# A change to a kernel

A Trainium2 kernel in Tile. Each change is traced through the code before it is run; then its result is given, and at the end why.

## The inputs

From the reference program:

~~~python
D_MODEL = 1024
BATCH = 1
SEQ = 128
DEPTH = 2
DEC_BATCH = 1
DEC_SEQ = 1024
PAST_LEN = 128
GRID_W = 64
N_EVEN = (DEPTH + 1) // 2
N_ODD = DEPTH // 2
EPS = 1e-6
HEAD_DIM = 64
A_Q_HEADS = 8
A_KV_HEADS = 2
A_GROUPS = A_Q_HEADS // A_KV_HEADS
WINDOW = 128
BLOCK = 128
ROPE_BASE = 10000.0
NEG_INF = -1e30
B_HEADS = 4
B_DK = 64
B_DV = 128
GLA_RANK = 16
GLA_NORMALIZER = 16.0
GLA_CHUNK = 64
A_WIDTH = A_Q_HEADS * HEAD_DIM
B_WIDTH = B_HEADS * B_DV
MIX_WIDTH = A_WIDTH + B_WIDTH
SIZES_EVEN = (A_Q_HEADS * HEAD_DIM, A_KV_HEADS * HEAD_DIM, A_KV_HEADS * HEAD_DIM,
              B_HEADS * B_DK, B_HEADS * B_DK, B_HEADS * B_DV, B_HEADS * B_DV, 2 * GLA_RANK)
P_EVEN = sum(SIZES_EVEN)
D_RNN = D_MODEL
LRU_BLOCK_W = 256
LRU_BLOCKS = D_RNN // LRU_BLOCK_W
CONV_W = 4
LRU_C = 8.0
D_FF = ((8 * D_MODEL + 3 * 256 - 1) // (3 * 256)) * 256
kernel_name = 'hybrid_diffusion_prefix_step'
~~~

The reference program's inputs, by name, type and shape:

~~~text
x_prompt: float32 [1, 128, 1024]
x_sample: float32 [1, 1024, 1024]
c: float32 [1, 1024]
cache_k: float32 [1, 1, 128, 2, 64]
cache_v: float32 [1, 1, 128, 2, 64]
state_gla: float32 [1, 1, 2, 4, 64, 128]
state_lru: float32 [1, 1, 2, 1024]
c_ctx: float32 [1024]
w_ada: float32 [2, 1024, 6144]
b_ada: float32 [2, 6144]
norm_mix: float32 [2, 1024]
norm_ffn: float32 [2, 1024]
w_in_even: float32 [1, 1024, 2336]
attn_sink: float32 [1, 8]
w_alpha: float32 [1, 2, 16, 256]
b_alpha: float32 [1, 2, 256]
gla_gain: float32 [1, 512]
w_out_even: float32 [1, 1024, 1024]
w_in_odd: float32 [1, 1024, 2048]
conv_w: float32 [1, 4, 1024]
conv_b: float32 [1, 1024]
w_gate_a: float32 [1, 2, 4, 256, 256]
b_gate_a: float32 [1, 2, 1024]
w_gate_x: float32 [1, 2, 4, 256, 256]
b_gate_x: float32 [1, 2, 1024]
lru_lambda: float32 [1, 2, 1024]
w_out_odd: float32 [1, 1024, 1024]
w_ffn_in: float32 [2, 1024, 5632]
w_ffn_out: float32 [2, 2816, 1024]
norm_final: float32 [1024]
~~~

## The kernel

This version passes the check below. Parts that the changes do not touch are left out, as marked.

~~~python
import contextlib
import functools
import numpy as np
import concourse.bass as bass
from concourse import mybir
F32 = mybir.dt.float32
F32R = mybir.dt.float32r
BF16 = mybir.dt.bfloat16
U8 = mybir.dt.uint8
AF = mybir.ActivationFunctionType
ALU = mybir.AluOpType
D = 1024
TC = 128
TL = 1024
T = TC + TL
CW = 384
NCH = T // CW
SB = T // 2
HW = SB // 2
HQ = HW // 2
U = T
NU = 34
DFF = 2816
NFF = DFF // 128
EPS = 1e-6
C_BADA = 0
C_NMIX = 96
C_NFFN = 112
C_NFIN = 128
C_CONVW = 136
C_CONVB = 168
C_BGA = 176
C_BGX = 192
C_LAM = 208
C_H0 = 224
C_GAIN = 240
C_BALPHA = 244
C_SINK = 248
NCOL = 256
def body(tc, A):
    nc = tc.nc
    ve, sc, pe, gp, sy = nc.vector, nc.scalar, nc.tensor, nc.gpsimd, nc.sync
    def f_(ap):
        return ap.bitcast(F32)
    with contextlib.ExitStack() as ctx:
        st = ctx.enter_context(tc.tile_pool(name="st", bufs=1))
        pu = ctx.enter_context(tc.tile_pool(name="pu", bufs=1))
        pw = ctx.enter_context(tc.tile_pool(name="pw", bufs=2))
        pt = ctx.enter_context(tc.tile_pool(name="pt", bufs=5))
        pm = ctx.enter_context(tc.tile_pool(name="pm", bufs=4, space=bass.MemoryType.PSUM))
        dr = ctx.enter_context(tc.tile_pool(name="dr", bufs=1, space=bass.MemoryType.DRAM))
        cols = st.tile([128, NCOL], F32, name="cols")
        mods = st.tile([128, 192], F32, name="mods")
        trash = st.tile([128, D], BF16, name="trash")
        ones = st.tile([128, 128], F32, name="ones")
        ident = st.tile([128, 128], F32, name="ident")
        epst = st.tile([128, 1], F32, name="epst")
        sct = st.tile([128, 8, 2], F32, name="sct")
        small = st.tile([128, 128], F32, name="small")
        stl = st.tile([128, 16], F32, name="stl")
        mq = st.tile([128, 2, 128], U8, name="mq")
        dls = st.tile([128, 36], F32, name="dls")
        dls0 = st.tile([128, 36], F32, name="dls0")
        pair = {}
        def up(i, dt=F32):
            pair[i] = pu.tile([128, 2 * U], dt, tag=f"u{i}", name=f"u{i}", bufs=1)
            return pair[i]
        def us(i, dt=F32):
            if i in (0, 32):
                return up(i, dt)[:, :U]
            if i in (1, 33):
                return pair[i - 1][:, U:]
            return pu.tile([128, U], dt, tag=f"u{i}", name=f"u{i}", bufs=1)
        def tmp(n=CW):
            t = pt.tile([128, CW], F32, name="t")
            return t[:, :n]
        wide = [0, 8]
        def mmps():
            if wide[0]:
                wide[0] = wide[0] % 8 + 1
                if wide[0] > 3 and wide[0] <= wide[1]:
                    return aux(*(("X", 2), ("X", 2), ("S", 2), ("S", 2), ("O", 1))[wide[0] - 4])
                if wide[0] > wide[1]:
                    wide[0] = 1
            return pm.tile([128, 512], F32, name="mm", bufs=3)
        def tmpa(n=CW):
            t = pt.tile([128, CW], F32, name="ta", bufs=3)
            return t[:, :n]
        def aux(tag="S", bufs=2):
            return pm.tile([128, 512], F32, name=tag, bufs=bufs)
        def uc(i, dt=F32):
            return pu.tile([128, D], dt, tag=f"c{i}", name=f"c{i}", bufs=1)
        wext = []
        wpos = [0]
        def wtile():
            if wext:
                wpos[0] = (wpos[0] + 1) % (4 + len(wext))
                if wpos[0] >= 4:
                    i = wext[wpos[0] - 4]
                    return uc(i - 100, F32R) if i >= 100 else us(i, F32R)[:, :D]
            return pw.tile([128, D], F32R, name="w", bufs=4)
        wcopy = [sc.copy]
        def wload(ap, n=D, slots=None, he=None):
            raw = pw.tile([128, D], F32, name="raw", bufs=3)
            sy.dma_start(out=raw[:, :n], in_=ap)
            if slots:
                hi, lo = us(slots[0], F32R), us(slots[1], F32R)
            else:
                hi, lo = wtile(), wtile()
            (he or wcopy[0])(hi[:, :n], raw[:, :n])
            gp.tensor_tensor(out=lo[:, :n], in0=raw[:, :n], in1=f_(hi[:, :n]), op=ALU.subtract)
            return hi, lo
        def split(hi, lo, src, e=None):
            sc.copy(hi, src)
            return (e or ve).tensor_tensor(out=lo, in0=src, in1=f_(hi), op=ALU.subtract)
        def mm3(ps, wh, wl, hh, hl, first, last):
            pe.matmul(ps, wh, hh, start=first, stop=False)
            pe.matmul(ps, wh, hl, start=False, stop=False)
            pe.matmul(ps, wl, hh, start=False, stop=last)
        def segs(a, w):
            return [(0, 128, 0), (128, w, 1)] if a == 0 else [(0, w, 1)]
        def mod(l, j, cond, k, n=1):
            i = ((l * 6 + j) * 2 + cond) * 8 + k
            return mods[:, i:i + n]
        def ch(c):
            return slice(c * CW, (c + 1) * CW)
# ... lines 127 to 132 left out
        X = [us(16 + k) for k in range(8)]
        def load_x(c):
            for k in range(8):
                sy.dma_start(out=X[k][:, ch(c)], in_=A["xT"][k, :, ch(c)])
# ... lines 137 to 145 left out
        def ada_pe(u):
            raw = us(8 + u)
            sy.dma_start(out=raw[:, :D], in_=A["w_ada0"][u])
            ps = aux("X", 2)
            for k in range(8):
                pe.matmul(ps[:, 0:2], raw[:, k * 128:(k + 1) * 128], sct[:, k], start=k == 0, stop=k == 7)
            ve.tensor_scalar(mods[:, u:u + 9:8], ps[:, 0:2], cols[:, C_BADA + u:C_BADA + u + 1], None, op0=ALU.add)
        adas = []
        def ada_unit(l, j, k, raw=None):
            if raw is None:
                raw = us(adas[0]) if adas else pw.tile([128, D], F32, name="raw", bufs=3)
            raw = raw[:, :D]
            sy.dma_start(out=raw, in_=A["w_ada"][l, j, k])
            b = cols[:, C_BADA + l * 48 + j * 8 + k:C_BADA + l * 48 + j * 8 + k + 1]
            for cond in range(2):
                ve.tensor_tensor_reduce(trash, raw, cb[cond], 1.0, b, ALU.mult, ALU.add,
                                        accum_out=mod(l, j, cond, k))
        def ada_fin(l, j):
            n0 = (C_NMIX if j == 1 else C_NFFN) + l * 8
            for cond in range(2):
                m = mod(l, j, cond, 0, 8)
                ve.scalar_tensor_tensor(m, m, 1.0, cols[:, n0:n0 + 8], op0=ALU.add, op1=ALU.mult)
        adaq = []
        def ada_step(n=1):
            for _ in range(n):
                if adaq:
                    f, a = adaq.pop(0)
                    f(*a)
        for l in range(2):
            for j in range(6):
                if l == 0 and j < 2:
                    continue
                for k in range(8):
                    adaq.append((ada_unit, (l, j, k)))
                if j in (1, 4):
                    adaq.append((ada_fin, (l, j)))
        def rstd_r(sq, n, tag, w=CW, keep="r"):
            ps = aux(tag) if tag else mmps()
            m = w // 3
            for b in range(3):
                pe.matmul(ps[0:m, CW + b:CW + b + 1], sq[:, b * m:(b + 1) * m], ones[:, 0:1], start=True, stop=True)
            r = pt.tile([128, 4], F32, name=keep, bufs=3)[0:m, :3]
            sc.activation(out=r, in_=ps[0:m, CW:CW + 3], func=AF.Sqrt, scale=1.0 / n, bias=epst[0:m, 0:1])
            ve.reciprocal(r, r)
            return r, ps
        def rstd_b(r, ps, w=CW):
            m = w // 3
            for b in range(3):
                pe.matmul(ps[:, b * m:(b + 1) * m], r[:, b:b + 1].to_broadcast([m, 128]), ident[0:m, 0:m],
                          start=True, stop=True)
            return ps[:, :w]
        def sumsq(X, a, w, out=None):
            accs = []
            for e, k0 in ((gp, 0), (ve, 4)) if w < CW else ((ve, 0), (gp, 4)):
                acc = out if out is not None and k0 == 0 else tmp(w)
                accs.append(acc)
                sc.activation(out=acc, in_=X[k0][:, a:a + w], func=AF.Square)
                for k in range(k0 + 1, k0 + 4):
                    s = tmp(w)
                    sc.activation(out=s, in_=X[k][:, a:a + w], func=AF.Square)
                    e.tensor_tensor(out=acc, in0=acc, in1=s, op=ALU.add)
            acc = accs[0]
            ve.tensor_tensor(out=acc, in0=acc, in1=accs[1], op=ALU.add)
            return acc
        def rstd_of(X, a, w=CW):
            r, ps = rstd_r(sumsq(X, a, w), D, "S", w)
            sd = tmp(w)
            sc.copy(sd, rstd_b(r, ps, w))
            return sd
        def norm_k(l, which, X, H, c, k, rs, inplace=False):
            jsh = 0 if which == 0 else 3
            a = c * CW
            xn = X[k][:, ch(c)] if inplace else tmp()
            gp.tensor_tensor(out=xn, in0=X[k][:, ch(c)], in1=rs, op=ALU.mult)
            h = tmp()
            for s0, s1, cond in segs(a, CW):
                aa, sh = mod(l, jsh + 1, cond, k), mod(l, jsh, cond, k)
                sc.activation(out=H[0][k][:, a + s0:a + s1], in_=xn[:, s0:s1], func=AF.Identity, scale=aa, bias=sh)
                ve.tensor_scalar(h[:, s0:s1], xn[:, s0:s1], aa, sh, op0=ALU.mult, op1=ALU.add)
            ve.tensor_tensor(out=H[1][k][:, ch(c)], in0=h, in1=f_(H[0][k][:, ch(c)]), op=ALU.subtract)
        def norm(l, which, X, H, c, inplace=False, rs=None):
            if rs is None:
                rs = rstd_of(X, c * CW)
            for k in range(8):
                norm_k(l, which, X, H, c, k, rs, inplace)
        def hslots(s):
            return [us(i, F32R) for i in s[:8]], [us(i, F32R) for i in s[8:]]
        def projc(w, H, evict, c):
            hi, lo = w
            ps = mmps()
            for k in range(8):
                s = slice(k * 128, (k + 1) * 128)
                mm3(ps[:, :CW], hi[:, s], lo[:, s], H[0][k][:, ch(c)], H[1][k][:, ch(c)], k == 0, k == 7)
            evict(c, ps[:, :CW])
        def proj(w, H, evict):
            for c in range(NCH):
                projc(w, H, evict, c)
        def proj2(ws, H, evicts):
            for c in range(NCH):
                for w, ev in zip(ws, evicts):
                    projc(w, H, ev, c)
        def resid(l, j, X, n, a, w, ps):
            for s0, s1, cond in segs(a, w):
                x = X[n][:, a + s0:a + s1]
                ve.scalar_tensor_tensor(x, ps[:, s0:s1], mod(l, j, cond, n), x, op0=ALU.mult, op1=ALU.add)
        def outproj(wmain, nk, nper, mix, l, j, X, spans, pst=None):
            for n0 in range(0, 8, nper):
                hi, lo = wload(wmain[n0 // nper], nper * nk * 128)
                for n in range(n0, n0 + nper):
                    for a, w, o in spans:
                        ps = (pst or mmps)()
                        for i in range(nk):
                            s = slice(((n - n0) * nk + i) * 128, ((n - n0) * nk + i + 1) * 128)
                            mm3(ps[:, :w], hi[:, s], lo[:, s], mix[i][0][:, o:o + w], mix[i][1][:, o:o + w],
                                i == 0, i == nk - 1)
                        resid(l, j, X, n, a, w, ps)
        def outlast(ws, ms, l, j, X, spans, after, pst=None):
            for a, w, o in spans:
                for n in range(8):
# ... lines 265 to 267 left out
                    ps = (pst or mmps)()
                    for i, ((hi, lo), m) in enumerate(zip(ws, ms)):
                        mm3(ps[:, :w], hi[:, s], lo[:, s], m[0][:, o:o + w], m[1][:, o:o + w], i == 0, i == len(ws) - 1)
                    resid(l, j, X, n, a, w, ps)
                after(a, w)
            while queue:
                queue.pop(0)()
        CHS = [(c * CW, CW, c * CW) for c in range(NCH)]
        HCHS = [(h * HW, HW, h * HW) for h in range(4)]
        queue = []
        def spread(r, o):
            sc.copy(o, rstd_b(r, mmps(), HW))
            return o
        def operands(l, X, sb, tslots, stg, rs):
            T, S = [], {}
            def modulated(kt):
                sa = S[kt] = us(stg[kt % 2])
                for q in range(2):
                    k = kt + 4 * q
                    for i in range(2):
                        t0 = sb * SB + i * HW
                        (ve if q == 0 else gp).tensor_tensor(out=sa[:, q * SB + i * HW:q * SB + (i + 1) * HW],
                                                             in0=X[k][:, t0:t0 + HW], in1=rs[i], op=ALU.mult)
                    for s0, s1, cond in segs(sb * SB, SB):
                        h = sa[:, q * SB + s0:q * SB + s1]
# ... lines 293 to 297 left out
            def step(kt):
# ... lines 299 to 302 left out
                sa = S[kt]
                b11, b12, b21, b22 = (sa[:, i * HW:(i + 1) * HW] for i in range(4))
                o = slice(kt * HW, (kt + 1) * HW)
                def put(i, src):
                    sc.copy(T[i][0][:, o], src)
                    (gp if i in (0, 4, 5) else ve).tensor_tensor(out=T[i][1][:, o], in0=src, in1=f_(T[i][0][:, o]),
                                                                 op=ALU.subtract)
                put(0, b11)
                put(4, b21)
                put(5, b22)
                for i, x, y in ((2, b12, b11), (1, b22, 2), (6, b21, 1), (3, b22, b12)):
                    t = (tmp if i in (1, 6) else tmpa)(HW)
                    ve.tensor_tensor(out=t, in0=x, in1=ts[y] if isinstance(y, int) else y, op=ALU.subtract)
                    ts[i] = t
# ... lines 317 to 319 left out
        def lead(l, X, tslots, stg):
            acc, r, T = {}, {}, []
            def after(a, w):
                if a < SB:
                    acc[a] = sumsq(X, a, w)
            def rstd(a):
                r[a] = rstd_r(acc[a], D, None, HW, "rh")[0]
            def first():
                rstd(HW)
                t, _, step = operands(l, X, 0, tslots, stg, [spread(r[a], tmp(HW)) for a in (0, HW)])
                T.append(t)
                queue.extend(functools.partial(step, kt) for kt in range(1, 4))
                step(0)
            queue.extend([lambda: None] * 3 + [functools.partial(rstd, 0)] + [lambda: None] * 1 + [first])
            return T, after
        def ffn(l, X, T, tslots, stg, mslots, ext, bg, nada, mid, after, finish=None):
            G = 3
            M = {}
            def fin(f, T):
                M[f] = m_ = us(mslots[f % 4], F32R)
                M[f] = (m_[:, :SB], m_[:, SB:])
                raw = []
                for u in (f, NFF + f):
                    r = pw.tile([128, D], F32, name="raw", bufs=3)
                    sy.dma_start(out=r, in_=A["w_fi"][l, u])
                    raw.append(r)
                a11, a12, a21, a22 = (raw[i // 2][:, i % 2 * 512:i % 2 * 512 + 512] for i in range(4))
                s12, s34 = us(stg[0])[:, :D], us(stg[1])[:, :D]
                s1, s2, s3, s4 = s12[:, :512], s12[:, 512:], s34[:, :512], s34[:, 512:]
                ah, al = wtile(), wtile()
                sc.copy(ah, raw[0])
                gp.tensor_tensor(out=al, in0=raw[0], in1=f_(ah), op=ALU.subtract)
                ve.tensor_tensor(out=s1, in0=a21, in1=a22, op=ALU.add)
                ve.tensor_tensor(out=s2, in0=s1, in1=a11, op=ALU.subtract)
                s12h, s12l = wtile(), wtile()
                sc.copy(s12h, s12)
                ve.tensor_tensor(out=s12l, in0=s12, in1=f_(s12h), op=ALU.subtract)
                gp.tensor_tensor(out=s3, in0=a11, in1=a21, op=ALU.subtract)
                ve.tensor_tensor(out=s4, in0=a12, in1=s2, op=ALU.subtract)
                s34h, s34l = wtile(), wtile()
                sc.copy(s34h, s34)
                gp.tensor_tensor(out=s34l, in0=s34, in1=f_(s34h), op=ALU.subtract)
                a2 = wtile()
                sc.copy(a2[:, :512], a22)
                ve.tensor_tensor(out=a2[:, 512:], in0=a22, in1=f_(a2[:, :512]), op=ALU.subtract)
                def wp(t, i):
                    return [x[:, i * 512:(i + 1) * 512] for x in t]
                P = ((wp((ah, al), 0), 0), (wp((ah, al), 1), 4), (wp((s12h, s12l), 1), 1), (wp((s12h, s12l), 0), 2),
                     (wp((s34h, s34l), 0), 3), (wp((s34h, s34l), 1), 5), ((a2[:, :512], a2[:, 512:]), 6))
                def mms(ps, j, kt):
                    (wh, wl), i = P[j]
                    s, t = slice(kt * 128, (kt + 1) * 128), slice(kt * HW, (kt + 1) * HW)
                    mm3(ps, wh[:, s], wl[:, s], T[i][0][:, t], T[i][1][:, t], kt == 0, kt == 3)
                pss = {}
                if f == 0:
                    for j in range(7):
                        pss[j] = mmps()[:, :HW]
                    for kt in range(4):
                        for j in range(7):
                            mms(pss[j], j, kt)
                def add(o, x, j):
                    if j in pss:
                        ps = pss[j]
                    else:
                        ps = mmps()[:, :HW]
                        for kt in range(4):
                            mms(ps, j, kt)
                    if x is None:
                        sc.copy(o, ps)
                    else:
                        ve.tensor_tensor(out=o, in0=x, in1=ps, op=ALU.add)
                    return ps
                c11, u2, u4, c22 = tmpa(HW), tmp(HW), tmp(HW), tmpa(HW)
                add(u2, None, 0)
                add(c11, u2, 1)
                sc.activation(out=c11, in_=c11, func=AF.Silu)
                add(u2, u2, 2)
                add(u4, u2, 3)
                p7 = add(c22, u4, 4)
                ve.tensor_tensor(out=u2, in0=u2, in1=p7, op=ALU.add)
                add(u4, u4, 5)
                sc.activation(out=u4, in_=u4, func=AF.Silu)
                gp.tensor_tensor(out=c22, in0=c22, in1=u4, op=ALU.mult)
                split(M[f][0][:, HW:], M[f][1][:, HW:], c22)
                add(u2, u2, 6)
                gp.tensor_tensor(out=u2, in0=u2, in1=c11, op=ALU.mult)
                return split(M[f][0][:, :HW], M[f][1][:, :HW], u2)
            wext.extend(ext)
            wpos[0] = 3 if l == 0 else wpos[0] % 4
            for sb in range(2):
                rs, rt = [], us(bg)
                t0 = sb * SB
                spans = [(t0, HW, 0), (t0 + HW, HW, HW)]
                last = [spans[0]] + [(t0 + HW + i * HQ, HQ, HW + i * HQ) for i in range(2)]
                for f in range(NFF):
                    if f in (8, 11):
                        h = (1 - sb) * 2 + f // 11
                        rs.append(sumsq(X, h * HW, HW, rt[:, f // 11 * HW:(f // 11 + 1) * HW]))
                    if f in (10, 13):
                        r = rstd_r(rs[f // 13], D, None, HW, "rh")[0]
                    if f in (11, 14):
                        spread(r, rs[f // 13])
                    if f in (15, 18) and l == 1 and sb == 1:
                        finish(f // 18 * HW, HW, rs[f // 18])
                    ins = fin(f, T)
                    with tc.issue_after(ins.ins):
                        ada_step(nada[sb])
                    if f == 2:
                        outlast([wload(A["w_fo1"][l, i]) for i in range(2)], [M[0], M[1]], l, 5, X, spans, lambda a, w: None)
                    if f > 2 and f % G == 2:
                        g = f // G - 1
                        outproj(A["w_fo"][l, g], G, 2, [M[g * G + 2 + i] for i in range(G)], l, 5, X, spans)
                ws = [wload(A["w_fo1"][l, 2 + i]) for i in range(2)]
                if sb == 0:
                    T, pre, step = operands(l, X, 1, tslots, stg, rs)
                    pre(0)
                    pre(1)
                    queue.extend(functools.partial(step, kt) for kt in range(4))
                else:
                    mid(rt)
                outlast(ws, [M[NFF - 2 + i] for i in range(2)], l, 5, X, spans if l * sb == 0 else last, after)
            del wext[:]
            wpos[0] = 0
        d_vb = dr.tile([9, 128, 512], F32, name="d_vb")
        d_qa = dr.tile([4, 128, T], F32, name="d_qa")
        d_b = dr.tile([4, 128, T], F32, name="d_b")
        d_qk = dr.tile([4, 128, T], F32, name="d_qk")
        d_r = dr.tile([4, 128, T], F32, name="d_r")
        d_oa = dr.tile([4, 128, T], F32, name="d_oa")
        d_x = dr.tile([8, 128, T], F32, name="d_x")
        d_y = dr.tile([8, 128, T], F32, name="d_y")
        rs = rstd_of(X, 0)
        H = [[None] * 8, [None] * 8]
        for k in range(8):
            ada_unit(0, 1, k, us(k if k > 1 else 30 + k))
            ada_pe(k)
            for cond in range(2):
                m = mod(0, 1, cond, k)
                ve.scalar_tensor_tensor(m, m, 1.0, cols[:, C_NMIX + k:C_NMIX + k + 1], op0=ALU.add, op1=ALU.mult)
            H[0][k], H[1][k] = us(k, F32R), us(8 + k, F32R)
            norm_k(0, 0, X, H, 0, k, rs, inplace=True)
        W = [[[us(24 + (hf * 2 + q) * 2 + part, F32R) for part in range(2)] for q in range(2)] for hf in range(2)]
        for hf in range(2):
            if hf == 1:
                load_x(1)
            for q in range(2):
                wh, wl = W[hf][q]
                if hf == 0:
                    land = us(32 + q)
                    sy.dma_start(out=land[:, :1088], in_=A["w_etm"][hf, q])
                for i, s in enumerate((slice(0, 544), slice(544, 1088))):
                    if hf == 0:
                        raw = land[:, s]
                    else:
                        raw = pw.tile([128, D], F32, name="raw", bufs=3)[:, :544]
                        sy.dma_start(out=raw, in_=A["w_etm"][hf, q][:, s])
                    sc.copy(wh[:, s], raw)
                    gp.tensor_tensor(out=wl[:, s], in0=raw, in1=f_(wh[:, s]), op=ALU.subtract)
        load_x(2)
        lrs3 = us(32)[:, :288].rearrange("p (b n) -> p b n", b=9)
        for blk in range(9):
            if blk in (3, 6):
                norm(0, 0, X, H, blk // 3, inplace=True)
            bs = slice(blk * 128, (blk + 1) * 128)
            for hf in range(2):
# ... lines 485 to 505 left out
        RM = us(23)
        gp.memset(RM, 1.0)
        rm = RM.rearrange("p (c t) -> p c t", t=64)
        gp.memset(rm[0:64, :, 0:1], 0.0)
        gp.memset(rm[64:128, :, 63:64], 0.0)
        walp = us(22)[0:32, :512].rearrange("p (h n) -> p h n", h=4)
        sy.dma_start(out=walp, in_=A["w_alp"])
        def gla_pre(hd):
            et, bt = us(31), us(30)
            bal = cols[:, C_BALPHA + hd:C_BALPHA + hd + 1]
            for c in range(NCH):
                ps = aux()
                pe.matmul(ps[:, :CW], walp[:, hd], lrt[:, ch(c)], start=True, stop=True)
# ... lines 519 to 528 left out
        COS, SIN = us(16), us(17)
        sy.dma_start(out=COS[:, :TL], in_=A["rope"][0])
        sy.dma_start(out=SIN[:, :TL], in_=A["rope"][1])
        def rope(t):
            x = t[:, TC:T]
            r = us(19)[:, :TL]
            ve.stream_shuffle(r, x, [(i + 16) % 32 for i in range(32)])
            ve.tensor_tensor(out=x, in0=x, in1=COS[:, :TL], op=ALU.mult)
            gp.tensor_tensor(out=r, in0=r, in1=SIN[:, :TL], op=ALU.mult)
            ve.tensor_tensor(out=x, in0=x, in1=r, op=ALU.add)
        def ev_to(t):
            def ev(c, ps):
                sc.copy(t[:, ch(c)], ps)
            return ev
        KA, VST = us(18), us(20)
        proj(wload(A["w_ef"][4]), H, ev_to(KA))
        sy.dma_start(out=A["o_ck"], in_=KA[:, :TC])
        rope(KA)
        proj(wload(A["w_ef"][5]), H, ev_to(VST))
        sy.dma_start(out=A["o_cv"], in_=VST[:, :TC])
        ada_step(1)
        KK = [[us(24 + g * 2 + part, F32R) for part in range(2)] for g in range(2)]
        VA = [us(28, F32R), us(29, F32R)]
        SM = us(30, F32R)
# ... lines 553 to 556 left out
        def va(part, blk):
            if blk == 9:
                return SM[:, part * 128:part * 128 + 128]
            return VA[part][:, blk * 128:(blk + 1) * 128]
        def kkc(g, part):
            o = 256 + (g * 2 + part) * 128
            return SM[:, o:o + 128]
# ... lines 564 to 569 left out
        def kstack(src, dst_hi, dst_lo, g):
            p = slice(g * 64, g * 64 + 64)
            for q in range(2):
                sc.copy(dst_hi[q * 64:q * 64 + 64], src[p])
            for q in range(2):
                ve.tensor_tensor(out=dst_lo[q * 64:q * 64 + 64], in0=src[p], in1=f_(dst_hi[p]), op=ALU.subtract)
# ... lines 576 to 579 left out
        for j in range(4):
            q = us(21 + j % 2)
            proj(wload(A["w_ef"][j]), H, ev_to(q))
            rope(q)
            sy.dma_start(out=d_qa[j], in_=q)
            ada_step(4)
        nsink = small[:, 0:8]
        sink = cols[:, C_SINK:C_SINK + 8]
# ... lines 588 to 591 left out
        def attention(b):
# ... lines 593 to 620 left out
            for g in range(2):
                i0 = 16 + ((b + 1) % 2) * 48 + g * 24
                mx, ssum, es, negm, den = (small[:, i0 + 4 * n:i0 + 4 * n + 4] for n in range(5))
                PU = [us(18 + 2 * g + n) for n in range(2)]
                P = [PU[i // 2][:, (i % 2) * 512:(i % 2) * 512 + w] for i in range(4)]
# ... lines 626 to 686 left out
        def ev_spill(dst, by):
            def ev(c, ps):
                t = tmp()
                if c != 1:
                    sc.mul(t, ps, by)
                else:
                    ve.tensor_scalar(t, ps, by, None, op0=ALU.mult)
                sy.dma_start(out=dst[:, ch(c)], in_=t)
            return ev
        GRP = ((0, 4), (4, 8), (8, 9))
        SETS = ((2, 8, 3, 4, 9, 15, 11, 0), (5, 8, 6, 7, 9, 10, 14, 32))
        G = {}
        atr = [0]
        def gla_init():
            mqf = tmpa(256)
            sy.dma_start(out=mqf, in_=A["gmask"])
            ve.tensor_copy(mq.rearrange("p a b -> p (a b)"), mqf)
            G["AT"] = [us(12), us(13)]
            for t in G["AT"]:
                gp.memset(t[:, :1024], 0.0)
        def gla_a(hd):
            sb, se, sq, sk, sks, sv, _, spr = SETS[hd % 2]
# ... lines 709 to 719 left out
            ks3 = kst.rearrange("p (c t) -> p c t", t=64)
            for c in range(NCH):
                for q, last in ((0, 63), (1, 0)):
                    p = slice(q * 64, q * 64 + 64)
# ... lines 724 to 726 left out
                sc.activation(out=kst[:, ch(c)], in_=kst[:, ch(c)], func=AF.Exp, scale=1.0 / 16)
                gp.tensor_tensor(out=kst[:, ch(c)], in0=kst[:, ch(c)], in1=kt[:, ch(c)], op=ALU.mult)
            dl = dls[:, hd:hd + 1]
            d0 = dls0[:, (hd % 2) * 18:(hd % 2) * 18 + 18]
# ... lines 731 to 736 left out
            sc.activation(out=et, in_=bt, func=AF.Exp, scale=1.0 / 16)
            gp.tensor_tensor(out=qt, in0=qt, in1=et, op=ALU.mult)
            sc.activation(out=et, in_=bt, func=AF.Exp, scale=-1.0 / 16)
            gp.tensor_tensor(out=kt, in0=kt, in1=et, op=ALU.mult)
            ktt = us(sb)
            for b0, b1 in GRP:
# ... lines 743 to 747 left out
            sini = pt.tile([128, CW], F32, name="ta", bufs=3)
# ... lines 749 to 751 left out
            KV = up(spr)
# ... lines 753 to 771 left out
            for p, ci, cz in ((F, 2, 0), (Bk, 17, 1)):
                gp.tensor_copy(s3[p, :, ci:ci + 1], sini[p, 0:128, None])
                gp.memset(s3[p, :, cz:cz + 1], 0.0)
            sy.dma_start(out=A["o_gla"][hd], in_=fin)
            G[hd] = (qt, kt, vb3, KV, d0, sb)
        def gla_b(hd):
            qt, kt, vb3, KV, d0, sb = G[hd]
            F, Bk = slice(0, 64), slice(64, 128)
            D0 = us(sb)
            sc.copy(D0.rearrange("p (v c) -> p v c", c=18), d0[:, None, :].to_broadcast([128, 64, 18]))
            for vh in range(2):
                kv = KV[:, vh * U:(vh + 1) * U]
                ve.tensor_tensor_scan(kv[F], D0[F], kv[F], 0.0, op0=ALU.mult, op1=ALU.add)
                ve.tensor_tensor_scan(kv[Bk, ::-1], D0[Bk, ::-1], kv[Bk, ::-1], 0.0, op0=ALU.mult, op1=ALU.add)
            G[hd] = (qt, kt, vb3, KV.rearrange("p (v c) -> p v c", c=18))
        def gla_c(hd):
            qt, kt, vb3, s3 = G[hd]
            def S(c):
                return s3[:, :, c]
            o32 = G[hd] = us(SETS[hd % 2][6])
            for b0, b1 in ((0, 4), (4, 8), (8, 9)):
                nb = b1 - b0
                t = G["AT"][atr[0] % 2]
                atr[0] += 1
                af, ab = t[:, 0:512], t[:, 512:1024]
                for q, at in ((0, af), (1, ab)):
                    ps = aux("X", 2)
                    p = slice(q * 64, q * 64 + 64)
                    for b in range(b0, b1):
                        pe.matmul(ps[:, (b - b0) * 128:(b - b0 + 1) * 128], kt[p, b * 128:(b + 1) * 128],
                                  qt[p, b * 128:(b + 1) * 128], start=True, stop=True)
                    ve.copy_predicated(at[:, :nb * 128].rearrange("p (b i) -> p b i", b=nb),
                                       mq[:, q:q + 1].to_broadcast([128, nb, 128]),
                                       ps[:, :nb * 128].rearrange("p (b i) -> p b i", b=nb))
                po = aux("O", 1)
                for b in range(b0, b1):
                    o = (b - b0) * 128
                    pe.matmul(po[:, o:o + 128], vb3[:, b], af[:, o:o + 128], start=True, stop=False)
                    pe.matmul(po[:, o:o + 128], vb3[:, b], ab[:, o:o + 128], start=False, stop=False)
                    for c in (2 * b, 2 * b + 1):
                        oc = o + (c % 2) * 64
                        pe.matmul(po[:, oc:oc + 64], S(c), qt[:, c * 64:(c + 1) * 64], start=False, stop=c % 2 == 1)
                sc.copy(o32[:, b0 * 128:b1 * 128], po[:, :nb * 128])
        def gla_d(hd):
            o32 = G[hd]
            gain = cols[:, C_GAIN + hd:C_GAIN + hd + 1]
            if hd == 3:
                OB[3] = (us(22, F32R), us(23, F32R))
            for c in range(NCH):
                s = tmpa()
                sc.activation(out=s, in_=o32[:, ch(c)], func=AF.Square)
                pb = rstd_b(*rstd_r(s, 128, "S"))
                sd = tmpa()
                ve.scalar_tensor_tensor(sd, pb, gain, o32[:, ch(c)], op0=ALU.mult, op1=ALU.mult)
                rt = tmpa()
                sy.dma_start(out=rt, in_=d_r[hd][:, ch(c)])
                ve.tensor_tensor(out=sd, in0=sd, in1=rt, op=ALU.mult)
                if hd == 3:
                    split(OB[3][0][:, ch(c)], OB[3][1][:, ch(c)], sd)
                else:
                    sy.dma_start(out=d_ob[hd][:, ch(c)], in_=sd)
        def ev_silu(dst):
            def ev(c, ps):
                t = tmp()
                sc.activation(out=t, in_=ps, func=AF.Silu)
                sy.dma_start(out=dst[:, ch(c)], in_=t)
            return ev
        d_ob = dr.tile([3, 128, T], F32, name="d_ob")
        OB = {}
        for i in range(9):
            attention(i - 1)
            if i < 8:
                proj(wload(A["w_ef"][6 + i]), H, ev_spill(d_qk[i], 0.125 if i < 2 else 1.0) if i < 4 else ev_silu(d_r[i - 4]))
            ada_step(1)
            if i == 8:
                gla_init()
                gla_a(0)
        OA = [(us(16 + 2 * j, F32R), us(17 + 2 * j, F32R)) for j in range(4)]
        for j in range(4):
            for c in range(NCH):
                t = tmp()
                sy.dma_start(out=t, in_=d_oa[j][:, ch(c)])
                split(OA[j][0][:, ch(c)], OA[j][1][:, ch(c)], t, gp)
        X = [us(24 + k) for k in range(8)]
        for k in range(8):
            sy.dma_start(out=X[k], in_=A["xT"][k])
        def out_a(n0):
            hi, lo = wload(A["w_eo"][n0 // 2])
            for n in (n0, n0 + 1):
                for c in range(NCH):
                    ps = mmps()
                    for i in range(4):
                        s = slice(((n - n0) * 4 + i) * 128, ((n - n0) * 4 + i + 1) * 128)
                        mm3(ps[:, :CW], hi[:, s], lo[:, s], OA[i][0][:, ch(c)], OA[i][1][:, ch(c)], i == 0, i == 3)
                    resid(0, 2, X, n, c * CW, CW, ps)
        gla_b(0)
        gla_a(1)
        gla_c(0)
        ada_step(2)
        gla_b(1)
        gla_d(0)
        out_a(0)
        gla_a(2)
        gla_c(1)
        ada_step(1)
        gla_b(2)
        gla_d(1)
        out_a(2)
        gla_a(3)
        gla_c(2)
        ada_step(1)
        gla_b(3)
        gla_d(2)
        out_a(4)
        gla_c(3)
        ada_step(0)
        gla_d(3)
        out_a(6)
        for hd in range(3):
            OB[hd] = (us(16 + 2 * hd, F32R), us(17 + 2 * hd, F32R))
            for c in range(NCH):
                t = tmp()
                sy.dma_start(out=t, in_=d_ob[hd][:, ch(c)])
                split(OB[hd][0][:, ch(c)], OB[hd][1][:, ch(c)], t, gp)
        ws = [wload(A["w_eo1"][i], slots=(32, 33) if i == 2 else None) for i in range(3)]
        wide[0] = 1
        outlast(ws[:2], [OB[0], OB[1]], 0, 2, X, CHS, lambda a, w: None)
        ws = [ws[2], wload(A["w_eo1"][3])]
        T0, after_m0 = lead(0, X, list(range(14)), [14, 15])
        outlast(ws, [OB[2], OB[3]], 0, 2, X, HCHS, after_m0)
        H1 = []
        def spill_x(c):
            for k in range(8):
                sy.dma_start(out=d_x[k][:, ch(c)], in_=X[k][:, ch(c)])
        rt0 = []
        def mid0(rt):
            rt0.append(rt)
            H1.extend(hslots(list(range(16))))
            spill_x(0)
            norm(1, 0, X, H1, 0, rs=rt[:, ch(0)])
        def after_f0(a, w):
            if a >= SB:
                c = a // HW - 1
                spread(rstd_r(sumsq(X, a, w), D, None, w, "rh")[0], rt0[0][:, a:a + w])
                spill_x(c)
                norm(1, 0, X, H1, c, rs=rt0[0][:, ch(c)])
        adas.append(16)
        ffn(0, X, T0[0], list(range(14)), [14, 15], [22, 23, 32, 33], [18, 19, 20, 21], 17, (1, 2), mid0, after_f0)
        ada_step(100)
        wext.extend([100, 101])
        wide[1] = 5
        lam = cols[:, C_LAM:C_LAM + 16]
        c8 = small[:, 0:16]
        t0, t1, t2, t3 = (small[:, 16 + 16 * i:32 + 16 * i] for i in range(4))
        nc8 = small[:, 80:96]
        ve.scalar_tensor_tensor(t0, lam, -1.0, lam, op0=ALU.mult, op1=ALU.min)
        sc.activation(out=t0, in_=t0, func=AF.Exp)
        ve.tensor_scalar(t1, t0, 1.0, None, op0=ALU.add)
        sc.activation(out=t2, in_=t1, func=AF.Ln)
        ve.tensor_scalar(t1, t1, -1.0, None, op0=ALU.add)
        ve.tensor_scalar(t3, t1, 0.0, None, op0=ALU.is_equal)
        ve.tensor_tensor(out=t1, in0=t1, in1=t3, op=ALU.add)
        ve.tensor_tensor(out=t2, in0=t2, in1=t3, op=ALU.add)
        ve.reciprocal(t1, t1)
        ve.tensor_tensor(out=t2, in0=t2, in1=t1, op=ALU.mult)
        ve.tensor_tensor(out=t2, in0=t2, in1=t0, op=ALU.mult)
        ve.tensor_scalar(t0, lam, -1.0, 0.0, op0=ALU.mult, op1=ALU.max)
        ve.tensor_tensor(out=t2, in0=t2, in1=t0, op=ALU.add)
        ve.tensor_scalar(c8, t2, 8.0, None, op0=ALU.mult)
        ve.tensor_scalar(nc8, t2, -8.0, None, op0=ALU.mult)
        SEG = ((0, TC), (TC, T))
        UT, UC, UHL = {}, {}, {}
        def ev_tov(t):
            def ev(c, ps):
                ve.tensor_copy(t[:, ch(c)], ps)
            return ev
        def uproj(blk, f):
            UT[f] = us(16 + f)
            proj(wload(A["w_oi"][8 + 2 * blk + f]), H1, ev_tov(UT[f]))
        def conv(blk):
            for f in range(2):
                j = 2 * blk + f
                x = UT[f]
                y = UC[f] = us(18 + f)
                def w(i):
                    return cols[:, C_CONVW + i * 8 + j:C_CONVW + i * 8 + j + 1]
                sc.activation(out=y, in_=x, func=AF.Identity, scale=w(2), bias=cols[:, C_CONVB + j:C_CONVB + j + 1])
                for i, d in ((0, -2), (1, -1), (3, 1)):
                    for s0, s1 in SEG:
                        o0, o1 = max(s0, s0 - d), min(s1, s1 - d)
                        ve.scalar_tensor_tensor(y[:, o0:o1], x[:, o0 + d:o1 + d], w(i), y[:, o0:o1],
                                                op0=ALU.mult, op1=ALU.add)
                UHL[f] = (us(20 + 2 * f, F32R), us(21 + 2 * f, F32R))
                split(UHL[f][0], UHL[f][1], y)
        d_yf = d_y
        d_g = dr.tile([8, 128, T], F32, name="d_g")
        d_yg = dr.tile([6, 2, 128, T], F32, name="d_yg")
        YG = {}
        def gates(blk, dr_):
            hi, lo = wload(A["w_g"][dr_, blk])
            st_ = {}
            for f in range(2):
                j = 2 * blk + f
                base = 30 if f else 24 + 3 * dr_
                R, I, Th = us(base), us(base + 1), us(base + 2)
                st_[f] = R, I, Th
                for gt, cb0 in ((0, C_BGA), (1, C_BGX)):
                    for c in range(NCH):
                        ps = aux(*(("S", 2), ("S", 2), ("O", 1))[c])
                        for k in range(2):
                            o = ((f * 2 + gt) * 2 + k) * 128
                            uh, ul = UHL[k]
                            mm3(ps[:, :CW], hi[:, o:o + 128], lo[:, o:o + 128], uh[:, ch(c)], ul[:, ch(c)],
                                k == 0, k == 1)
                        bc = cols[:, cb0 + dr_ * 8 + j:cb0 + dr_ * 8 + j + 1]
                        if gt == 0:
                            sc.activation(out=R[:, ch(c)], in_=ps[:, :CW], func=AF.Sigmoid, bias=bc)
                        else:
                            s = tmp()
                            sc.activation(out=s, in_=ps[:, :CW], func=AF.Sigmoid, bias=bc)
                            ve.tensor_tensor(out=I[:, ch(c)], in0=s, in1=UC[f][:, ch(c)], op=ALU.mult)
            cc = [slice(dr_ * 8 + 2 * blk + f, dr_ * 8 + 2 * blk + f + 1) for f in range(2)]
            for f in range(2):
                R, I, Th = st_[f]
                ins = sc.activation(out=Th, in_=R, func=AF.Tanh, scale=c8[:, cc[f]])
            with tc.issue_after(ins.ins):
                for f in range(2):
                    R, I, Th = st_[f]
                    ins = sc.activation(out=R, in_=R, func=AF.Exp, scale=nc8[:, cc[f]])
            for f in range(2):
                R, I, Th = st_[f]
                for c in range(NCH):
                    q = tmpa()
                    ve.tensor_tensor(out=q, in0=R[:, ch(c)], in1=R[:, ch(c)], op=ALU.mult)
                    ve.scalar_tensor_tensor(Th[:, ch(c)], q, 1.0, Th[:, ch(c)], op0=ALU.add, op1=ALU.mult)
            for f in range(2):
                R, I, Th = st_[f]
                sc.activation(out=Th, in_=Th, func=AF.Sqrt)
            for f in range(2):
                R, I, Th = st_[f]
                j = 2 * blk + f
                ve.tensor_tensor(out=I, in0=I, in1=Th, op=ALU.mult)
                h0 = cols[:, C_H0 + dr_ * 8 + j:C_H0 + dr_ * 8 + j + 1]
                if dr_ == 0:
                    ve.tensor_tensor_scan(Th[:, 0:TC], R[:, 0:TC], I[:, 0:TC], 0.0, op0=ALU.mult, op1=ALU.add)
                    ve.tensor_tensor_scan(Th[:, TC:T], R[:, TC:T], I[:, TC:T], h0, op0=ALU.mult, op1=ALU.add)
                    ve.tensor_copy(stl[:, j:j + 1], Th[:, TC - 1:TC])
                    sy.dma_start(out=d_yf[j], in_=Th)
                else:
                    Tr, Rr, Ir = Th[:, ::-1], R[:, ::-1], I[:, ::-1]
                    ve.tensor_tensor_scan(Tr[:, 0:TL], Rr[:, 0:TL], Ir[:, 0:TL], h0, op0=ALU.mult, op1=ALU.add)
                    ve.tensor_tensor_scan(Tr[:, TL:T], Rr[:, TL:T], Ir[:, TL:T], 0.0, op0=ALU.mult, op1=ALU.add)
                    ve.tensor_copy(stl[:, 8 + j:9 + j], Th[:, 0:1])
                    if j >= 6:
                        YG[j] = (us(18 + 2 * (j - 5), F32R), us(19 + 2 * (j - 5), F32R))
                    for c in range(NCH):
                        yf = tmpa()
                        sy.dma_start(out=yf, in_=d_yf[j][:, ch(c)])
                        g = tmpa()
                        sy.dma_start(out=g, in_=d_g[j][:, ch(c)])
                        gp.tensor_tensor(out=yf, in0=yf, in1=Th[:, ch(c)], op=ALU.add)
                        ve.tensor_tensor(out=yf, in0=yf, in1=g, op=ALU.mult)
                        if j < 6:
                            yh = pair[32][:, U:][:, ch(c)].bitcast(F32R)
                            split(yh, yf.bitcast(F32R), yf)
                            sy.dma_start(out=d_yg[j, 0][:, ch(c)], in_=f_(yh))
                            sy.dma_start(out=d_yg[j, 1][:, ch(c)], in_=yf)
                        else:
                            split(YG[j][0][:, ch(c)], YG[j][1][:, ch(c)], yf)
        def gproj(j):
            def ev(c, ps):
                g = tmp()
                sc.activation(out=g, in_=ps, func=AF.Gelu_apprx_tanh)
                sy.dma_start(out=d_g[j][:, ch(c)], in_=g)
            proj(wload(A["w_oi"][j]), H1, ev)
        def ygload(j, s0):
            YG[j] = (us(s0, F32R), us(s0 + 1, F32R))
            for i in range(2):
                gp.dma_start(out=YG[j][i], in_=d_yg[j, i])
        for f in range(2):
            UT[f] = us(16 + f)
        proj2([wload(A["w_oi"][8 + f]) for f in range(2)], H1, [ev_tov(UT[f]) for f in range(2)])
        wcopy[0] = gp.tensor_copy
        conv(0)
        gproj(0)
        for blk in range(3):
            gates(blk, 0)
            uproj(blk + 1, 0)
            gproj(2 * blk + 1)
            gates(blk, 1)
            uproj(blk + 1, 1)
            conv(blk + 1)
            gproj(2 * blk + 2)
        gates(3, 0)
        gproj(7)
        gates(3, 1)
        wcopy[0] = sc.copy
        sy.dma_start(out=A["o_lru"], in_=stl)
        for j in range(5):
            ygload(j, 2 * j)
        X1 = [us(s) for s in (10, 11, 12, 13, 14, 15, 16, 17)]
        for k in range(8):
            sy.dma_start(out=X1[k], in_=d_x[k])
        outproj(A["w_oo"], 5, 1, [YG[j] for j in range(5)], 1, 2, X1, CHS)
        ygload(5, 18)
        ws = [wload(A["w_oo1"][i], slots=(32, 33) if i == 0 else None) for i in range(3)]
        tslots1 = list(range(10)) + [24, 25, 26, 27]
        wide[1] = 8
        T1, after_m1 = lead(1, X1, tslots1, [28, 29])
        outlast(ws, [YG[5], YG[6], YG[7]], 1, 2, X1, HCHS, after_m1)
        wide[1] = 8
        def after_f1(a, w):
            if a >= SB + HW:
                late.append((a, w, rstd_all(X1, a, w)))
            elif a >= SB:
                finish(a, w, rstd_of(X1, a, w))
            if a + w == T:
                for z in late:
                    finish(*z, [us(28), us(29)] if z[0] >= SB + HW else None)
        late = []
        def rstd_all(X, a, w):
            ps = mmps()[:, :w]
            for i in range(2):
                acc = tmp(w)
                sc.activation(out=acc, in_=X[4 * i][:, a:a + w], func=AF.Square)
                for k in range(4 * i + 1, 4 * i + 4):
                    s = tmp(w)
                    sc.activation(out=s, in_=X[k][:, a:a + w], func=AF.Square)
                    ve.tensor_tensor(out=acc, in0=acc, in1=s, op=ALU.add)
                pe.matmul(ps, ones, acc, start=i == 0, stop=i == 1)
            r = tmpa(w)
            sc.activation(out=r, in_=ps, func=AF.Sqrt, scale=1.0 / D, bias=epst[:, 0:1])
            ve.reciprocal(r, r)
            return r
        def finish(a, w, rs, ys=None):
            for k in range(8):
                x = X1[k][:, a:a + w]
                y = ys[k // 4][:, k % 4 * w:(k % 4 + 1) * w] if ys else x
                ve.scalar_tensor_tensor(y, x, cols[:, C_NFIN + k:C_NFIN + k + 1], rs, op0=ALU.mult, op1=ALU.mult)
                if not ys:
                    sy.dma_start(out=A["o_y"][k, :, a:a + w], in_=y)
                elif k % 2 == 1:
                    y = ys[k // 4][:, (k % 4 - 1) * w:(k % 4 + 1) * w].rearrange("p (k t) -> p k t", k=2)
                    sy.dma_start(out=A["o_y"][k - 1:k + 1, :, a:a + w].rearrange("k p t -> p k t"), in_=y)
        ffn(1, X1, T1[0], tslots1, [28, 29], [22, 23, 32, 33], [31, 18, 19, 20, 21], 30, (0, 0), lambda rt: None, after_f1, finish)
_OUTS = {"o_y": (8, 128, T), "o_ck": (128, 128), "o_cv": (128, 128), "o_gla": (4, 128, 128), "o_lru": (128, 16)}
def prep(i):
    i = {k: np.asarray(v) for k, v in i.items()}
    c_ = np.ascontiguousarray
    f = np.float32
    def colv(a):
        return a.reshape(-1, 128).T
    P = {}
    def units(w, kk=8):
        return c_(w.reshape(kk, 128, -1, 128).transpose(2, 1, 0, 3)).reshape(-1, 128, kk * 128)
# ... lines 1127 to 1150 left out
    P["w_eo1"] = c_(i["w_out_even"][0][512:].reshape(4, 128, 1024))
    P["w_oi"] = units(i["w_in_odd"][0])
    g = np.stack([i["w_gate_a"][0], i["w_gate_x"][0]])
    g = g.reshape(2, 2, 4, 2, 128, 2, 128)
# ... lines 1155 to 1163 left out
    colsn = np.tile(np.arange(64, dtype=f), 16)
# ... lines 1165 to 1167 left out
    sgn = np.tile(np.concatenate([-np.ones(16, f), np.ones(16, f)]), 2)
    cs, sn = np.cos(ang).T, (np.sin(ang) * sgn).T
    P["rope"] = c_(np.stack([np.tile(cs, (2, 1)), np.tile(sn, (2, 1))]).astype(f))
# ... lines 1171 to 1179 left out
def post(r):
    y = np.asarray(r["o_y"]).reshape(1024, T).T
    yp, ys = np.ascontiguousarray(y[:TC])[None], np.ascontiguousarray(y[TC:])[None]
    ck = np.ascontiguousarray(np.asarray(r["o_ck"]).T).reshape(1, 1, 128, 2, 64)
    cv = np.ascontiguousarray(np.asarray(r["o_cv"]).T).reshape(1, 1, 128, 2, 64)
    gl = np.ascontiguousarray(np.asarray(r["o_gla"]).reshape(4, 2, 64, 128).transpose(1, 0, 2, 3)).reshape(1, 1, 2, 4, 64, 128)
    lr = np.ascontiguousarray(np.asarray(r["o_lru"]).T).reshape(1, 1, 2, 1024)
    return yp, ys, ck, cv, gl, lr
def kernel(**inputs):
# ... lines 1189 to 1191 left out
    P = prep(inputs)
    nc = _bacc.Bacc("TRN2", target_bir_lowering=False, num_devices=1)
    arrays, A = {}, {}
    for n, a in P.items():
        arrays[f"in_{n}_dram"] = a
        A[n] = nc.dram_tensor(f"in_{n}_dram", a.shape, mybir.dt.from_np(a.dtype), kind="ExternalInput").ap()
    for n, s in _OUTS.items():
        A[n] = nc.dram_tensor(f"out_{n}_dram", s, F32, kind="ExternalOutput").ap()
# ... lines 1200 to 1204 left out
~~~

## The check

Each version is built for the chip and then run in the instruction-level simulator with its race detector on. The run must end, and the outputs must be finite and agree with the reference within bounds. A version can fail by a data race, a semaphore race, a deadlock, NaN or inf, wrong values, a read of memory that it has not written, or a refusal by the build. The simulator fills memory that was never written with NaN and refuses most reads of bytes that still belong to an earlier tile. Tile gives a tile its slot at its first write; tiles of one tag take their slots in the order in which the code first writes them, while other ready work may be reordered; a deadlock over slots is found when the kernel is built.

## Change 1, to the kernel above

~~~diff
--- before.py
+++ after.py
@@ -867,19 +867,19 @@
         gla_b(0)
         gla_a(1)
         gla_c(0)
-        ada_step(2)
+        ada_step(1)
         gla_b(1)
         gla_d(0)
         out_a(0)
         gla_a(2)
         gla_c(1)
-        ada_step(1)
+        ada_step(0)
         gla_b(2)
         gla_d(1)
         out_a(2)
         gla_a(3)
         gla_c(2)
-        ada_step(1)
+        ada_step(0)
         gla_b(3)
         gla_d(2)
         out_a(4)
~~~

### Trace

1. The diff, hunk by hunk:
   - After `gla_c(0)`, `ada_step(2)` becomes `ada_step(1)`.
   - After `gla_c(1)`, `ada_step(1)` becomes `ada_step(0)`.
   - After `gla_c(2)`, `ada_step(1)` becomes `ada_step(0)`.
   - Each touches only how far `adaq` has been popped, and so when columns of `mods` are written, with a `raw` slot (tag `raw`, 3 buffers), `trash`, and a DMA from `w_ada` per unit. No shape or PSUM bank changes.

2. The queue order. The construction loop skips l=0 with j<2. Its entries by index are:
   - l=0: j=2 is 0-7, j=3 is 8-15, j=4 is 16-23, `ada_fin(0,4)` is 24, j=5 is 25-32.
   - l=1: j=0 is 33-40, j=1 is 41-48, fin is 49, j=2 is 50-57, j=3 is 58-65, j=4 is 66-73, fin is 74, j=5 is 75-82.
   - The total is 83 entries.

3. Pops before the changed lines. `ada_step(1)` after the VST projection gives 1. Four trips of `ada_step(4)` bring 17. Nine trips of `ada_step(1)` in the attention loop bring 26. Parts of `attention`, `gla_a` and the block loop are left out; no unseen pop is assumed. The old version then pops 2+1+1+0 = 4, reaching 30; the new one pops 1+0+0+0 = 1, reaching 27.

4. Are the gates of layer 0's mixer written when `out_a` reads them? `resid(0, 2, X, n, ...)` reads j=2, entries 0-7. These were popped before the attention loop, since 17 > 7. Closed.

5. Does `lead(0, ...)` find its scale and shift? `operands` needs j=3 and j=4 with the fin, up to entry 24. Its modulation lines are partly left out, but with 27 popped, entries 0-26 are traced, so entry 24 is covered. Closed by the count of 26 before `gla_b(0)`.

6. Is the layer 0 FFN gate, j=5, complete at its first read? In `ffn(0, ...)` `nada` is `(1, 2)`, so sb=0 pops one entry per f:
   - After f=0: old 31, new 28.
   - After f=1: old 32, new 29.
   - After f=2: old 33, new 30.

   Then, in the same trip, `if f == 2: outlast(..., 0, 5, X, spans, ...)` runs. Its loop `for n in range(8)` calls `resid(l, j, X, n, a, w, ps)`, which reads `mod(0, 5, cond, n)`. The old count is exactly 33, entries 0-32, ending with j=5, k=7. The new count covers entries 0-29, so j=5 has only k=0..4.

7. Which bytes are missing? `mod` gives index ((0*6+5)*2+cond)*8+k, which is 80+k for cond 0 and 88+k for cond 1. Columns 85, 86, 87 and 93, 94, 95 are pending. Could another writer cover them? `ada_pe(u)` writes `mods[:, u:u+9:8]`, columns 0-15. The prologue `ada_unit(0, 1, k, ...)` writes 16-31. `ada_fin` rewrites only j=1 and j=4. No printed line initialises these columns; lines 127-132 are left out and show nothing either way. The exact match of 33 in the old schedule fits with there being no hidden pops.

8. Could the scheduler place the late writes before the read? Entries 30-32 are issued by the code at f=3, 4, 5, after the read at f=2. The dependence derived from code order is therefore write-after-read: the later `accum_out` write must wait for `resid`. Reordering ready work cannot turn it into the producer. This also excludes a race on those columns.

9. What does the read return? `mods` comes from `st`, bufs=1, allocated once and open through the whole body. Its bytes do not belong to an earlier tile in the printed code, so a stale-tile refusal does not apply. They hold the NaN fill. In `resid`, `ve.scalar_tensor_tensor(x, ps, mod(...), x, op0=ALU.mult, op1=ALU.add)` multiplies by that scalar per partition. For n=5 in the first sb=0 span (a=0, w=288), the segments are 0-128 with column 85 and 128-288 with column 93. All of `X[5]` there becomes NaN, and n=6, 7 likewise. `sumsq` at f=8, of the other half, stays clean, but `mid0` and `spill_x` carry `X` onward into layer 1 and `o_y`.

10. The remaining consumers. At f=5 the count is 33, so `outproj` reads written gates, but X is already spoiled. By the end of sb=0 the new count is 27+22 = 49, and sb=1 adds up to 44, draining the queue before `mid0` needs fin entry 49. `ada_step(100)` finds nothing left. With fewer `raw` uses earlier, the tag's order is still the code's order, and each `raw` use completes through its own consumers, so no slot cycle arises.

11. Weighing: the deciding fault is the read of six unwritten gate columns at f=2, sb=0, fixed by code order on every schedule. Since the bytes hold NaN in a live tile, the forecast is NaN in X on the way; a report phrased as an unwritten read is the nearest alternative. An escape would be additional pops in left-out lines.

Verdict before the run: it produces NaN or inf (chance of passing: 6 in 100).

### Result

The version read memory that it had not written, or went out of bounds.

~~~text
RuntimeError: Attempt to read data for sbuf tensor mods_73 (id: 7) accessed memory that's uninitialized
~~~

## Trying a fix

Step 6 found this fault: `mods_73` (id: 7) is the tile `mods`, whose layer 0, j=5 gates for k=5..7 are read at f=2 with 30 entries popped. A repair must reach 33 there; popping two per trip for f=0..2 does so and keeps all three reduced counts.

~~~diff
--- before.py
+++ after.py
@@ -424,5 +424,5 @@
                     ins = fin(f, T)
                     with tc.issue_after(ins.ins):
-                        ada_step(nada[sb])
+                        ada_step(2 if f < 3 else nada[sb])
                     if f == 2:
                         outlast([wload(A["w_fo1"][l, i]) for i in range(2)], [M[0], M[1]], l, 5, X, spans, lambda a, w: None)
~~~

From 27, the trips f=0, 1, 2 reach 29, 31, 33, so entry 32 is written before `outlast` reads it. Later counts equal those of the passing kernel: 52 after sb=0, then drained. In sb=1 the value stays 2, and layer 1 finds an empty queue. The added units reuse `us(16)` as sb=1 already does, with no new tile or space. The remaining risk is a slot cycle in those early trips, which looks small. Chance of passing: 93 in 100.

The patched version passed the check.

The pass confirms that gate entries 25-32 are now written before the read at f=2; the patched version was not run on a chip. It cures the fault and keeps all three reduced counts. What it gives up is the even pace of one unit per trip: three more units fall into f=0..2 of the first half. `ada_step(3)` in place of `ada_step(0)` after `gla_c(3)` would also reach 33; no run tested that.

## Why change 1 failed

The rule is that a consumer takes its value only from writes placed before it in code order, so each paced queue entry has to be popped before its first reader. It comes from the code's order, and dependencies follow that order. Before the change, 30 entries popped ahead of `ffn` met the need at f=2 exactly, with none to spare. A chip would be harmed too (not run): `resid` would scale the projection `ps` by whatever those SBUF bytes held.

The trace in hindsight. The trace had the right cause but the wrong way of failing: it expected NaN, and the run stopped at the unwritten read. Step 6 decided it and holds, with the 27 of step 3. Step 9 is false in "All of `X[5]` there becomes NaN": the simulator refused the read of `mods`, so no result was formed. Its sentence that `mid0` and `spill_x` carry `X` onward, and "but X is already spoiled" in step 10, fall with it. Step 11 is false in forecasting "NaN in X on the way" ahead of the unwritten read, which the check lists as a failure of its own and which is met first. Steps 3 and 7 rested on left-out lines for further pops and for an initial write of `mods`; the message settles that neither covered every column read. The patched version passed with its pops set for exactly 33 at f=2, and no second fault showed.

To carry over. When a change thins out a paced work queue, count the entries popped by each consumer's first read, in code order, and compare with the last entry that it needs, even where a later trip catches up.
